# A change to a kernel

A Trainium2 kernel in Tile for eight cores. Each change is traced through the code before it is run; then its result is given, and at the end why.

## The inputs

From the reference program:

~~~python
D_MODEL = 1024
BATCH = 1
SEQ = 512
DEPTH = 1
D_PLE = 256
N_ATTN_HEADS = 8
HEAD_DIM = 64
D_ATTN = N_ATTN_HEADS * HEAD_DIM
N_GMLP_GROUPS = 8
GMLP_GROUP_DIM = 64
D_GMLP = N_GMLP_GROUPS * GMLP_GROUP_DIM
D_MIX = D_ATTN + D_GMLP
D_IN_PROJ = 3 * D_ATTN + 2 * D_GMLP
D_FF = 4 * D_MODEL
MOBA_BLOCK = 256
MOBA_TOPK = 3
Q_CHUNK = 128
GMLP_CHUNK = 128
ROPE_THETA = 500000.0
ROPE_DIM = HEAD_DIM // 4
NORM_EPS = 1e-6
NEG_INF = -1e30
kernel_name = "hymba_moba_gmlp_hybrid_layer"
_drawn_inputs = setup_float32
def setup_float32(seed: int = 0) -> dict:
    key = jax.random.key(0)
    ks = jax.random.split(key, 20)
    f32 = jnp.float32
    def nrm(k, shape, scale):
        return jax.random.normal(k, shape, f32) * scale
    def gain(k, shape):
        return 1.0 + 0.05 * jax.random.normal(k, shape, f32)
    return {
        "x": jax.random.normal(ks[0], (BATCH, SEQ, D_MODEL), f32),
        "p": jax.random.normal(ks[1], (DEPTH, BATCH, SEQ, D_PLE), f32),
        "mix_pre_g": gain(ks[2], (DEPTH, D_MODEL)),
        "w_in": nrm(ks[3], (DEPTH, D_MODEL, D_IN_PROJ), D_MODEL ** -0.5),
        "gmlp_ln_g": gain(ks[4], (DEPTH, D_GMLP)),
        "gmlp_ln_b": nrm(ks[5], (DEPTH, D_GMLP), 0.02),
        "w_s": nrm(ks[6], (DEPTH, N_GMLP_GROUPS, GMLP_CHUNK, GMLP_CHUNK), GMLP_CHUNK ** -0.5),
        "b_s": 1.0 + 0.1 * jax.random.normal(ks[7], (DEPTH, N_GMLP_GROUPS, GMLP_CHUNK), f32),
        "attn_out_g": gain(ks[8], (DEPTH, D_ATTN)),
        "gmlp_out_g": gain(ks[9], (DEPTH, D_GMLP)),
        "w_o": nrm(ks[10], (DEPTH, D_MIX, D_MODEL), D_MIX ** -0.5),
        "mix_post_g": gain(ks[11], (DEPTH, D_MODEL)),
        "mlp_pre_g": gain(ks[12], (DEPTH, D_MODEL)),
        "w_up": nrm(ks[13], (DEPTH, D_MODEL, D_FF), D_MODEL ** -0.5),
        "w_down": nrm(ks[14], (DEPTH, D_FF, D_MODEL), D_FF ** -0.5),
        "mlp_post_g": gain(ks[15], (DEPTH, D_MODEL)),
        "w_ple": nrm(ks[16], (DEPTH, D_PLE, D_MODEL), D_PLE ** -0.5),
        "w_ple_gate": nrm(ks[17], (DEPTH, D_MODEL, D_MODEL), D_MODEL ** -0.5),
        "b_ple_gate": nrm(ks[18], (DEPTH, D_MODEL), 0.02),
        "ple_post_g": gain(ks[19], (DEPTH, D_MODEL)),
    }
def setup_float32(seed=0):
    import zlib
    import numpy as np
    out = dict(_drawn_inputs(seed))
    spreads = {}
    factors = {}
    for name, (base, spread) in spreads.items():
        noise = np.random.default_rng([zlib.crc32(name.encode()), seed]).standard_normal(out[name].shape)
        drawn = base * np.exp(spread * noise) if base else spread * noise
        out[name] = __import__('jax').numpy.asarray(drawn.astype(out[name].dtype))
    for name, factor in factors.items():
        out[name] = (out[name] * factor).astype(out[name].dtype)
    return out
def setup_inputs():
    return {k: jnp.asarray(v).astype(jnp.bfloat16) for k, v in setup_float32(0).items()}
~~~

## The kernel

This version passes the check below. Lines that stand in the diff are not repeated here, as marked.

~~~python
import numpy as np
import ml_dtypes
from concourse import mybir
import concourse.bass as bass
F32 = mybir.dt.float32
BF = mybir.dt.bfloat16
AF = mybir.ActivationFunctionType
ALU = mybir.AluOpType
AX = mybir.AxisListType
W8 = ("core_a", "core_b", "hbm")
G8 = [list(range(8))]
EPS = 1e-6
NEG = -1e30
def input_shard_spec():
    return {
        "gmlp_ln_g": (None, W8),
        "gmlp_ln_b": (None, W8),
        "w_s": (None, W8, None, None),
        "b_s": (None, W8, None),
        "w_up": (None, None, W8),
        "w_down": (None, W8, None),
    }
def _tables():
    pos = np.arange(512, dtype=np.float32)
    half = 8
    inv = np.float32(500000.0) ** (-np.arange(half, dtype=np.float32) / np.float32(half))
    ang = pos[:, None] * inv[None, :].astype(np.float32)
    cos, sin = np.cos(ang), np.sin(ang)
    c16 = np.concatenate([cos, cos], 1).reshape(4, 128, 16).transpose(1, 0, 2)
    s16 = np.concatenate([-sin, sin], 1).reshape(4, 128, 16).transpose(1, 0, 2)
    i = np.arange(128)
    quad = (i[:, None] % 32 == i[None, :] % 32).astype(np.float32)
    f32 = np.concatenate([c16.reshape(128, 64), s16.reshape(128, 64), quad], 1).astype(np.float32)
    ident = np.eye(128, dtype=np.float32)
    cmask = np.where(i[None, :] <= i[:, None], 0.0, NEG).astype(np.float32)
    tril_t = (i[:, None] <= i[None, :]).astype(np.float32)
    sel = np.zeros((128, 2, 32), np.float32)
    for r in range(8):
        for k in range(16):
            for m in range(2):
                sel[r * 16 + k, m, m * 16 + k] = 1
    ind = np.zeros((128, 2), np.float32)
    ind[:64, 0] = 1
    ind[64:, 1] = 1
    ones = np.zeros((128, 64), np.float32)
    ones[0] = 1
    qind = np.zeros((128, 128), np.float32)
    for q in range(4):
        qind[q, q * 32:(q + 1) * 32] = 1
    b16 = np.concatenate([cmask, tril_t, sel.reshape(128, 64), ones, ind, qind], 1).astype(ml_dtypes.bfloat16)
    return f32, b16, ident.astype(ml_dtypes.bfloat16)
def kernel(tc, ins, outs):
    nc = tc.nc
    out = outs[0]
    V, S, P, T, SP = nc.vector, nc.scalar, nc.gpsimd, nc.tensor, nc.sync
    f32np, b16np, idnp = _tables()
    f32d = nc.inline_tensor(f32np, name="tab_f32")
    b16d = nc.inline_tensor(b16np, name="tab_b16")
    idd = nc.inline_tensor(idnp, name="tab_id")
    E = mybir.EngineType
    with tc.sbuf_pool(name="sb", bufs=1) as sb, tc.psum_pool(name="ps", bufs=1) as psp:
        def st(shape, dt, name, bufs=1):
            return sb.tile(shape, dt, name=name, bufs=bufs)
        def pa(shape=(128, 512), dt=F32):
            return psp.tile(list(shape), dt, name="pa", tag="pa", bufs=4)
# ... lines 66 to 78 stand in the diff
        bsr = st([1, 128], BF, "bsr")
        G4 = st([4, 4, 256], BF, "G4")
        xr = st([64, 1024], BF, "xr")
        psb = st([64, 256], BF, "psb")
        wo = st([128, 8, 1024], BF, "wo")
        wup = st([128, 8, 512], BF, "wup")
# ... lines 85 to 132 stand in the diff
        def load_psb():
            for i in range(2):
                SP.dma_start(out=psb[i * 32:(i + 1) * 32, :], in_=ins["p"][0, 0, bass.ds(pid_s * 32 + i * 256, 32), :])
        def load_ple():
            V.memset(wple[:, :, 0:1], 0.0)
            for k in range(2):
                SP.dma_start(out=wple[:, k, :], in_=ins["w_ple"][0, k * 128:(k + 1) * 128, :])
        def load_wgt(k):
            V.memset(wgt[:, k, 0:1], 0.0)
            SP.dma_start(out=wgt[:, k, :], in_=wgtv[:, k, :])
        wz = st([128, 512], BF, "wz")
        V.memset(wz[:], 0.5)
        ident = ident_t[:]
        cmask = cb[:, 0:128]
        trilt = cb[:, 128:256]
        sel = cb[:, 256:320].rearrange("p (m c) -> p m c", m=2)
        ones1 = cb[0:1, 320:384]
        ind = cb[:, 384:386]
        qind = cb[0:4, 386:514]
        C16 = cf[:, 0:64].rearrange("p (c o d) -> p c o d", c=4, o=1)
        S16 = cf[:, 64:128].rearrange("p (c o d) -> p c o d", c=4, o=1)
        quad = cf[:, 128:256]
        nhalf = st([128, 4], F32, "nhalf")
        V.memset(nhalf[:], -0.5)
        H = range(2)
        st_src = [st([128, 2, 6], F32, f"st_src{i}") for i in H]
        st_all = [st([128, 8, 2, 6], F32, f"st_all{i}") for i in H]
        mixT = [st([128, 256], BF, f"mixT{i}") for i in H]
        mixA = [st([128, 8, 32], BF, f"mixA{i}") for i in H]
        hTm = [st([128, 8, 32], BF, f"hTm{i}") for i in H]
        hTa = [st([128, 8, 8, 32], BF, f"hTa{i}") for i in H]
        part = [st([128, 1024], BF, f"part{m}") for m in range(4)]
        pall = [st([128, 1024], BF, f"pall{m}") for m in range(4)]
        ob = [st([128, 256], BF, f"ob{i}") for i in H]
        oall = [st([128, 8, 256], BF, f"oall{i}") for i in H]
        opieces = {0: ((0, 128),), 1: tuple((q * 32, q * 32 + 32) for q in range(4))}
        so = [t[:] for t in st_all + mixA + hTa + pall] + [oall[i][a:b] for i in H for a, b in opieces[i]]
        with tc.collective(replica_groups=G8, shared_outs=so, sems=len(so)) as cc, \
                tc.manual_schedule(engines={E.PE, E.DVE, E.Activation}):
            sem_it = iter(cc.sems)
            def bcast(dst, src, **kw):
                sm = next(sem_it)
                inc = cc.remote_dma_broadcast_einops(dst, src, remote_sem=sm, **kw)
                return sm, inc
            def warm(n, wp=None):
                if wp is None:
                    wp = pa()[:]
                for _ in range(n):
                    T.matmul(wp, lhsT=wz[:, 0:wp.shape[0]], rhs=wz[:, 0:wp.shape[1]], start=True, stop=True)
            def v2(name, w=1, dt=F32):
                return [st([128, w], dt, f"{name}{i}") for i in H]
# ... lines 184 to 195 stand in the diff
                jk = st([128, 1024], BF, "jk", bufs=2)
                acc = ssx[c // 2][:, c % 2:c % 2 + 1]
                if eng is S:
                    S.activation(jk[:], xs[c][:], AF.Square, accum_out=acc)
                else:
                    eng.scalar_tensor_tensor(jk[:], xs[c][:], 1.0, xs[c][:], ALU.mult, ALU.mult, accum_out=acc)
            def x_tr(c):
# ... lines 203 to 241 stand in the diff
            def qk_tr(i):
# ... lines 243 to 254 stand in the diff
                sp = sps[c] = pa()
                qT = qkT[c // 2][:, 0, (c % 2) * 128:(c % 2 + 1) * 128]
                lo = 0
                if c >= 2:
                    T.matmul(sp[:, 0:256], lhsT=qT, rhs=qkT[0][:, 1, :], start=True, stop=False)
                    lo = 256
                n = (c + 1) * 128
                T.matmul(sp[:, lo:n], lhsT=qT, rhs=qkT[c // 2][:, 1, 0:n - lo], start=(c < 2), stop=False)
                T.matmul(sp[:, c * 128:n], lhsT=ident, rhs=cmask, start=False, stop=True)
            prs = [st([128, 512], BF, f"pr{c}") for c in range(4)]
            pTs = [st([128, 4, 128], BF, f"pT{c}") for c in range(4)]
            nms = [st([128, 1], F32, f"nms{c}") for c in range(4)]
            rss = [st([128, 1], F32, f"rss{c}") for c in range(4)]
            ris = [st([128, 1], F32, f"ris{c}") for c in range(4)]
            def mx(c):
                V.tensor_reduce(nms[c][:], sps[c][:, 0:(c + 1) * 128], AX.X, ALU.max, negate=True)
            def ex(c):
                n = (c + 1) * 128
                S.activation(prs[c][:, 0:n], sps[c][:, 0:n], AF.Exp, bias=nms[c][:, 0:1], accum_out=rss[c][:])
            def psc(c, eng):
                n = (c + 1) * 128
                V.reciprocal(ris[c][:], rss[c][:])
                eng.tensor_scalar(prs[c][:, 0:n], prs[c][:, 0:n], ris[c][:, 0:1], None, ALU.mult)
            def ptr(c, cp):
                pps = pt([128, 4, 128])
# ... lines 280 to 302 stand in the diff
            vg = [st([128, 2, 64], BF, f"vg{i}") for i in H]
            def aggr(i):
                for j in H:
                    V.bn_aggr(mv[i][:, j, :], st_all[i][:, :, j, :])
                V.tensor_scalar(lv[i][:], mv[i][:, :, 1], EPS, None, ALU.add)
# ... lines 308 to 329 stand in the diff
                    T.matmul(gp[:], lhsT=qind, rhs=G4[:, j, :], start=True, stop=True)
                    S.copy(grow[j][:], gp[:])
                else:
                    i = j - 3
                    xp = pa([128, 256])
                    for q in range(4):
                        T.matmul(xp[q * 32:(q + 1) * 32, :], lhsT=ident[0:64, i * 32:(i + 1) * 32], rhs=xr[:, q * 256:(q + 1) * 256],
                                 start=True, stop=True)
                    S.copy(xmy[i][:], xp[:])
            mixG = [st([128, 8, 32], BF, f"mixG{i}") for i in H]
            sq = [st([128, 8, 32], BF, f"sq{i}") for i in H]
            mrag, rag = v2("mrag", 2), v2("rag", 2)
# ... lines 342 to 347 stand in the diff
            jv = st([128, 256], BF, "jv")
            def quad_sum(ss):
                pp = pm([128, 1])
# ... lines 351 to 360 stand in the diff
                for r in range(8):
                    for q in range(4):
                        T.matmul(rps[q * 32:(q + 1) * 32, :], lhsT=sq[i][:, r, :], rhs=ind, start=(r == 0), stop=(r == 7))
                V.tensor_scalar(mrag[i][:], rps[:], 1.0 / 512, EPS, ALU.mult, ALU.add)
                P.tensor_tensor(rag[i][:], mrag[i][:], nhalf[:, 0:2], ALU.pow)
            def wo_mm(i):
                psA[i], psB[i] = pa([128, 256]), pa([128, 256])
                for r in range(8):
                    for q in range(4):
                        for b, ps in ((0, psA[i]), (1, psB[i])):
                            T.matmul(ps[q * 32:(q + 1) * 32, :], lhsT=mixG[i][b * 64:(b + 1) * 64, r, :],
                                     rhs=wo[b * 64:(b + 1) * 64, r, q * 256:(q + 1) * 256], start=(r == 0), stop=(r == 7))
            def wo_b(i):
                S.activation(o1[i][:], psA[i][:], AF.Copy, scale=rag[i][:, 0:1])
                V.scalar_tensor_tensor(o[i][:], psB[i][:], rag[i][:, 1:2], o1[i][:], ALU.mult, ALU.add)
                V.scalar_tensor_tensor(jv[:], o[i][:], 1.0, o[i][:], ALU.mult, ALU.mult, accum_out=ss1[i][:])
                P.tensor_tensor(og[i][:], o[i][:], grow[0][:], ALU.mult)
            def wo_c(i):
                pp = quad_sum(ss1[i][:])
                V.tensor_scalar(m1[i][:], pp[:], 1.0 / 1024, EPS, ALU.mult, ALU.add)
                P.tensor_tensor(r1[i][:], m1[i][:], nhalf[:, 0:1], ALU.pow)
            def wo_d(i):
                V.scalar_tensor_tensor(h1b[i][:], og[i][:], r1[i][:, 0:1], xmy[i][:], ALU.mult, ALU.add)
                hps = pt([128, 2, 4, 32])
                for j in range(2):
# ... lines 386 to 391 stand in the diff
                V.scalar_tensor_tensor(h1[i][:], og[i][:], r1[i][:, 0:1], xmy[i][:], ALU.mult, ALU.add)
                V.scalar_tensor_tensor(jv[:], h1[i][:], 1.0, h1[i][:], ALU.mult, ALU.mult, accum_out=ss2[i][:])
            def h1_b(i):
                pp = quad_sum(ss2[i][:])
                V.tensor_scalar(t2_[i][:], pp[:], 1.0 / 1024, EPS, ALU.mult, ALU.add)
                V.scalar_tensor_tensor(e2[i][:], t2_[i][:], EPS, t2_[i][:], ALU.mult, ALU.mult)
            ple = v2("ple_", 256)
            pTt = st([128, 2, 64], BF, "pTt")
            ffT = st([128, 4, 4, 8, 16], BF, "ffT")
            def ple_tr():
                ppt = pt([128, 2, 64])
                for k in range(2):
                    T.transpose(ppt[:, k, :], psb[:, k * 128:(k + 1) * 128], ident[0:64, 0:64])
                V.tensor_copy(pTt[:], ppt[:])
            def ple_proj(i):
                plp = pa([128, 256])
                for k in range(2):
                    for q in range(4):
                        T.matmul(plp[q * 32:(q + 1) * 32, :], lhsT=pTt[:, k, i * 32:(i + 1) * 32], rhs=wple[:, k, q * 256:(q + 1) * 256],
                                 start=(k == 0), stop=(k == 1))
                S.activation(ple[i][:], plp[:], AF.Copy, scale=0.5)
            def up(i, f):
                ups = pa([128, 256])
                for k in range(8):
                    T.matmul(ups[:], lhsT=wup[:, k, f * 128:(f + 1) * 128], rhs=hTa[i][:, :, k, :], start=(k == 0), stop=(k == 7))
                rl1 = st([128, 256], F32, "relu", bufs=2)
                S.activation(rl1[:], ups[:], AF.Relu)
                rv = rl1[:].rearrange("p (r m k) -> p m r k", r=8, m=2)
                V.tensor_tensor(ffT[:, f, i * 2:i * 2 + 2], rv, rv, ALU.mult)
            def down(m, h):
                dn = pa()
                for f in range(4):
                    T.matmul(dn[:], lhsT=ffT[:, f, m].rearrange("p r k -> p (r k)"),
                             rhs=wdn[:, f, h * 512:(h + 1) * 512], start=(f == 0), stop=(f == 3))
                (V.tensor_copy if h == 0 else S.copy)(part[m][:, h * 512:(h + 1) * 512], dn[:])
# ... lines 427 to 467 stand in the diff
            def p_fin(i):
                pp = quad_sum(ss4[i][:])
                V.tensor_scalar(m4[i][:], pp[:], 1.0 / 1024, EPS, ALU.mult, ALU.add)
                P.tensor_tensor(r4[i][:], m4[i][:], nhalf[:, 0:1], ALU.pow)
                V.scalar_tensor_tensor(ob[i][:], tg[i][:], r4[i][:, 0:1], h2[i][:], ALU.mult, ALU.add)
                ov = out[0].rearrange("(i R r) (q f) -> i q r R f", R=8, i=2, q=4)
                sent = []
                for a, b in opieces[i]:
                    sent.append(bcast(oall[i][a:b], ob[i][a:b], repeat="R p f -> S p R f"))
                for (a, b), (sm, inc) in zip(opieces[i], sent):
                    cc.wait_inc(sm, inc, acquire=[oall[i][a:b]])
# ... lines 479 to 636 stand in the diff
~~~

## The check

Each version is built for the chip and then run in the instruction-level simulator with its race detector on. The run must end, and the outputs must be finite and agree with the reference within bounds. A version can fail by a data race, a semaphore race, a deadlock, NaN or inf, wrong values, a read of memory that it has not written, or a refusal by the build. The simulator fills memory that was never written with NaN and refuses most reads of bytes that still belong to an earlier tile. Tile gives a tile its slot at its first write; tiles of one tag take their slots in the order in which the code first writes them, while other ready work may be reordered; a deadlock over slots is found when the kernel is built. The race detector takes semaphore waits and drains, with what follows from them, as order. Queue order serves between TensorE's matmuls and transposes, except in the row-tile case below; on another engine it does not order a compute instruction's write after an earlier compute instruction's read, whatever the distance. It also counts as data races, when nothing orders them, two engines on one PSUM bank and 32-partition quadrant, reads included; two matmuls from different row tiles of one tiling mode into one bank and quadrant; and two Pool instructions in which different Q7 cores both read or both write the same 16 partitions, the cores being counted from each operand's start partition. A wait on an engine's compute instruction covers its earlier compute instructions. Most reads of SBUF or PSUM bytes last written under another tensor's name are refused, padding included.

## Change 1, to the kernel above

~~~diff
--- before.py
+++ after.py
@@ -66,13 +66,15 @@
         def pt(shape, dt=BF):
             return psp.tile(list(shape), dt, name="pt", tag="pt", bufs=2)
         def pm(shape, dt=F32):
-            return psp.tile(list(shape), dt, name="pm", tag="pm", bufs=2)
+            return psp.tile(list(shape), dt, name="pm", tag="pm", bufs=1)
+        def po(shape, dt=F32):
+            return psp.tile(list(shape), dt, name="po", tag="po", bufs=1)
         xs = [st([128, 1024], BF, f"x{c}") for c in range(4)]
         win = st([128, 8, 5, 64], BF, "win")
         ident_t = st([128, 128], BF, "ident")
         cb = st([128, 514], BF, "cb")
         cf = st([128, 256], F32, "cf")
-        gst = st([24, 128], BF, "gst")
+        gst = st([32, 128], BF, "gst")
         ws = st([128, 128], BF, "ws")
         lng = st([128, 64], BF, "lng")
         lnb = st([128, 64], BF, "lnb")
@@ -85,48 +87,49 @@
         wdn = st([128, 4, 1024], BF, "wdn")
         wple = st([128, 2, 1024], BF, "wple")
         wgt = st([128, 8, 1024], BF, "wgt")
-        S.preload_act_table(AF.Gelu)
         def load_x(eng, c):
             eng.dma_start(out=xs[c][:], in_=ins["x"][0, c * 128:(c + 1) * 128, :])
+        S.dma_start(out=ident_t[:], in_=idd[:])
         load_x(SP, 0)
-        S.dma_start(out=ident_t[:], in_=idd[:])
-        SP.dma_start(out=gst[0:8, :], in_=ins["mix_pre_g"][0].rearrange("(k p) -> k p", p=128))
         load_x(S, 1)
+        S.preload_act_table(AF.Gelu)
+        P.dma_start(out=gst[0:8, :], in_=ins["mix_pre_g"][0].rearrange("(k p) -> k p", p=128))
         pid_s = SP.partition_id()
         w5 = ins["w_in"][0].rearrange("(kt p) (b h d) -> p kt b h d", p=128, b=5, h=8)
-        for kt in range(8):
-            SP.dma_start(out=win[:, kt],
-                         in_=w5[:, kt, :, bass.ds(pid_s, 1), :].rearrange("p b o d -> p b (o d)"))
+        for a, b in ((0, 2), (2, 4), (4, 6), (6, 8)):
+            SP.dma_start(out=win[:, a:b],
+                         in_=w5[:, a:b, :, bass.ds(pid_s, 1), :].rearrange("p k b o d -> p k b (o d)"))
         SP.dma_start(out=cf[:], in_=f32d[:])
         load_x(SP, 2)
         SP.dma_start(out=cb[:], in_=b16d[:])
+        SP.dma_start(out=ws[:], in_=ins["w_s"][0, 0])
         load_x(SP, 3)
-        SP.dma_start(out=ws[:], in_=ins["w_s"][0, 0])
         P.dma_start(out=lnb[:], in_=ins["gmlp_ln_b"][0:1, :].broadcast_to([128, 64]))
         P.dma_start(out=bsr[:], in_=ins["b_s"][0, 0:1, :])
         P.dma_start(out=lng[:], in_=ins["gmlp_ln_g"][0:1, :].broadcast_to([128, 64]))
         P.dma_start(out=gst[16:24, 0:64], in_=ins["attn_out_g"][0].rearrange("(k p) -> k p", p=64))
         P.dma_start(out=gst[16:24, 64:128], in_=ins["gmlp_out_g"][0].rearrange("(k p) -> k p", p=64))
+        P.dma_start(out=gst[24:32, :], in_=ins["mlp_post_g"][0].rearrange("(k p) -> k p", p=128))
         P.dma_start(out=gst[8:16, :], in_=ins["mlp_pre_g"][0].rearrange("(k p) -> k p", p=128))
         for j, nm_ in enumerate(("mix_post_g", "mlp_post_g", "ple_post_g", "b_ple_gate")):
             P.dma_start(out=G4[:, j, :], in_=ins[nm_][0].rearrange("(q f) -> q f", q=4))
         wov = ins["w_o"][0].rearrange("(b r d) n -> b d r n", b=2, d=64)
         def load_wo(b, r):
             SP.dma_start(out=wo[b * 64:(b + 1) * 64, r:r + 2, :], in_=wov[b, :, r:r + 2, :])
-        load_wo(0, 0)
-        load_wo(1, 0)
-        for i in range(2):
-            SP.dma_start(out=xr[i * 32:(i + 1) * 32, :], in_=ins["x"][0, bass.ds(pid_s * 32 + i * 256, 32), :])
-        for r in range(2, 8, 2):
+        def load_wo2(r):
+            V.memset(wo[:, r:r + 2, 0:1], 0.0)
             load_wo(0, r)
             load_wo(1, r)
+        def load_xr():
+            V.memset(xr[:, 0:1], 0.0)
+            for i in range(2):
+                SP.dma_start(out=xr[i * 32:(i + 1) * 32, :], in_=ins["x"][0, bass.ds(pid_s * 32 + i * 256, 32), :])
         wupv = ins["w_up"][0].rearrange("(k p) n -> p k n", p=128)
         wdnv = ins["w_down"][0].rearrange("(k p) n -> p k n", p=128)
         wgtv = ins["w_ple_gate"][0].rearrange("(k p) n -> p k n", p=128)
-        def load_wup():
-            for k in range(0, 8, 2):
-                V.memset(wup[:, k:k + 2, 0:1], 0.0)
-                SP.dma_start(out=wup[:, k:k + 2, :], in_=wupv[:, k:k + 2, :])
+        def load_wup(k):
+            V.memset(wup[:, k:k + 2, 0:1], 0.0)
+            SP.dma_start(out=wup[:, k:k + 2, :], in_=wupv[:, k:k + 2, :])
         def load_wdn(f):
             V.memset(wdn[:, f, 0:1], 0.0)
             SP.dma_start(out=wdn[:, f, :], in_=wdnv[:, f, :])
@@ -184,12 +187,11 @@
             ssx = v2("ssx", 2)
             ms = v2("ms", 2)
             rx = v2("rx", 2)
-            A = [st([128, 320], BF, f"A{c}") for c in range(4)]
+            A = [st([128, 2, 320], BF, f"A{i}") for i in H]
             qkT = [st([64, 2, 256], BF, f"qkT{i}") for i in H]
             uT = [st([128, 256], BF, f"uT{i}") for i in H]
             xT = [st([128, 8, 128], BF, f"xT{c}") for c in range(4)]
-            gT_ps = pm([128, 24], BF)
-            gT = st([128, 24], F32, "gT")
+            gT = st([128, 32], F32, "gT")
             pj = {}
             tpx = {}
             def x_sq(c, eng):
@@ -203,39 +205,33 @@
                 tpx[c] = pt([128, 8, 128])
                 for k in range(8):
                     T.transpose(tpx[c][:, k, :], xs[c][:, k * 128:(k + 1) * 128], ident)
-            def x_cp(c, cp, a=0, b=8):
-                cp(xT[c][:, a:b, :], tpx[c][:, a:b, :])
+            def x_cp(c, a=0, b=8):
+                V.tensor_tensor(xT[c][:, a:b, :], tpx[c][:, a:b, :],
+                                gT[:, a:b].rearrange("p (k o) -> p k o", o=1).broadcast_to([128, b - a, 128]), ALU.mult)
             def x_r(i):
                 V.tensor_scalar(ms[i][:], ssx[i][:], 1.0 / 1024, EPS, ALU.mult, ALU.add)
                 P.tensor_tensor(rx[i][:], ms[i][:], nhalf[:, 0:2], ALU.pow)
-            def fold(k):
-                V.tensor_scalar(win[:, k, 0, :], win[:, k, 0, :], gT[:, k:k + 1], 0.125, ALU.mult, ALU.mult)
-                V.tensor_scalar(win[:, k, 1:5, :], win[:, k, 1:5, :], gT[:, k:k + 1], None, ALU.mult)
             def proj(ks, cs):
                 for k in ks:
                     for c in cs:
                         T.matmul(pj[c][:], lhsT=xT[c][:, k, :], rhs=win[:, k].rearrange("p b d -> p (b d)"),
                                  start=(k == 0), stop=(k == 7))
             def evac(c):
-                V.tensor_scalar(A[c][:, 0:192], pj[c][:, 0:192], rx[c // 2][:, c % 2:c % 2 + 1], None, ALU.mult)
+                V.tensor_scalar(A[c // 2][:, c % 2, 0:192], pj[c][:, 0:192], rx[c // 2][:, c % 2:c % 2 + 1], None, ALU.mult)
             def gelu(c):
-                S.activation(A[c][:, 192:320], pj[c][:, 192:320], AF.Gelu, scale=rx[c // 2][:, c % 2:c % 2 + 1])
-            def rope(c):
-                qk = A[c][:, 0:128].rearrange("p (b d) -> p b d", b=2)
-                t1 = st([128, 2, 16], F32, "t1", bufs=4)
-                t2 = st([128, 2, 16], F32, "t2", bufs=4)
-                return [
-                    lambda: V.tensor_tensor(t1[:], qk[:, :, 0:16], C16[:, c].broadcast_to([128, 2, 16]), ALU.mult),
-                    lambda: V.tensor_tensor(t2[:, :, 0:8], qk[:, :, 8:16], S16[:, c, :, 0:8].broadcast_to([128, 2, 8]), ALU.mult),
-                    lambda: V.tensor_tensor(t2[:, :, 8:16], qk[:, :, 0:8], S16[:, c, :, 8:16].broadcast_to([128, 2, 8]), ALU.mult),
-                    lambda: V.tensor_tensor(qk[:, :, 0:16], t1[:], t2[:], ALU.add)]
-            def rope2(i):
-                a, b = rope(2 * i), rope(2 * i + 1)
-                for f in a[:3] + b[:3] + a[3:] + b[3:]:
-                    f()
+                S.activation(A[c // 2][:, c % 2, 192:320], pj[c][:, 192:320], AF.Gelu, scale=rx[c // 2][:, c % 2:c % 2 + 1])
+            def rope(i):
+                qk = A[i][:, :, 0:128].rearrange("p c (b d) -> p c b d", b=2)
+                t1 = st([128, 2, 2, 16], F32, "t1", bufs=2)
+                t2 = st([128, 2, 2, 16], F32, "t2", bufs=2)
+                cs = slice(2 * i, 2 * i + 2)
+                V.tensor_tensor(t1[:], qk[:, :, :, 0:16], C16[:, cs].broadcast_to([128, 2, 2, 16]), ALU.mult)
+                V.tensor_tensor(t2[:, :, :, 0:8], qk[:, :, :, 8:16], S16[:, cs, :, 0:8].broadcast_to([128, 2, 2, 8]), ALU.mult)
+                V.tensor_tensor(t2[:, :, :, 8:16], qk[:, :, :, 0:8], S16[:, cs, :, 8:16].broadcast_to([128, 2, 2, 8]), ALU.mult)
+                V.tensor_tensor(qk[:, :, :, 0:16], t1[:], t2[:], ALU.add)
             def stats(i):
                 for j in H:
-                    V.bn_stats(st_src[i][:, j, :], A[2 * i + j][:, 256:320])
+                    V.bn_stats(st_src[i][:, j, :], A[i][:, j, 256:320])
                 sm, inc = bcast(st_all[i][:].rearrange("p r c s -> p r (c s)"), st_src[i][:].rearrange("p c s -> p (c s)"),
                                 repeat="R p f -> S p R f")
                 cc.wait_inc(sm, inc, acquire=[st_all[i][:]])
@@ -243,12 +239,15 @@
                 qps = pt([64, 2, 2, 128])
                 for j in H:
                     for b in H:
-                        T.transpose(qps[:, b, j, :], A[2 * i + j][:, b * 64:(b + 1) * 64], ident)
-                V.tensor_copy(qkT[i][:], qps[:].rearrange("p b j d -> p b (j d)"))
+                        T.transpose(qps[:, b, j, :], A[i][:, j, b * 64:(b + 1) * 64], ident)
+                V.tensor_scalar(qkT[i][:, 0, :], qps[:, 0].rearrange("p j d -> p (j d)"), 0.125, None, ALU.mult)
+                V.tensor_copy(qkT[i][:, 1, :], qps[:, 1].rearrange("p j d -> p (j d)"))
+            for i in H:
+                V.memset(uT[i][0:64, :], 1.0)
             def u_tr(i):
                 ups = pt([128, 2, 128])
                 for j in H:
-                    T.transpose(ups[64:128, j, :], A[2 * i + j][:, 192:256], ident)
+                    T.transpose(ups[64:128, j, :], A[i][:, j, 192:256], ident)
                 S.copy(uT[i][64:128, :], ups[64:128].rearrange("p j d -> p (j d)"))
             sps = {}
             def scores(c):
@@ -280,23 +279,22 @@
                 for k in range(c + 1):
                     T.transpose(pps[:, k, :], prs[c][:, k * 128:(k + 1) * 128], ident)
                 cp(pTs[c][:, 0:c + 1, :], pps[:, 0:c + 1, :])
-            psO, psG = {}, {}
+            psM = {}
             wsT = st([128, 128], BF, "wsT")
             def ws_prep():
                 wsT_ps = pt([128, 128])
                 T.transpose(wsT_ps[:], ws[:], ident)
                 V.tensor_tensor(wsT[:], wsT_ps[:], trilt, ALU.mult)
             def g_bias(i):
-                psO[i] = pm([128, 256])
-                psG[i] = pm([128, 256])
+                psM[i] = po([128, 256])
                 w2 = wsT[:].rearrange("p (o t) -> p o t", o=1).broadcast_to([128, 2, 128])
                 b2 = bsr[:].rearrange("p (o t) -> p o t", o=1).broadcast_to([1, 2, 128])
-                T.matmul(psG[i][64:128, :], lhsT=lnb[:], rhs=w2, start=True, stop=False)
-                T.matmul(psG[i][64:128, :], lhsT=ones1, rhs=b2, start=False, stop=False)
+                T.matmul(psM[i][64:128, :], lhsT=lnb[:], rhs=w2, start=True, stop=False)
+                T.matmul(psM[i][64:128, :], lhsT=ones1, rhs=b2, start=False, stop=False)
             def pv(c):
                 j = c % 2
                 for k in range(c + 1):
-                    T.matmul(psO[c // 2][0:64, j * 128:(j + 1) * 128], lhsT=A[k][:, 128:192], rhs=pTs[c][:, k, :], start=(k == 0), stop=(k == c))
+                    T.matmul(psM[c // 2][0:64, j * 128:(j + 1) * 128], lhsT=A[k // 2][:, k % 2, 128:192], rhs=pTs[c][:, k, :], start=(k == 0), stop=(k == c))
             mv = [st([128, 2, 2], F32, f"mv{i}") for i in H]
             lv, rl = v2("lv", 2), v2("rl", 2)
             vn = [st([128, 2, 64], BF, f"vn{i}") for i in H]
@@ -308,22 +306,21 @@
                 P.tensor_tensor(rl[i][:], lv[i][:], nhalf[:, 0:2], ALU.pow)
             def ln_apply(i):
                 for j in H:
-                    V.tensor_scalar(vn[i][:, j, :], A[2 * i + j][:, 256:320], mv[i][:, j, 0:1], rl[i][:, j:j + 1], ALU.subtract, ALU.mult)
+                    V.tensor_scalar(vn[i][:, j, :], A[i][:, j, 256:320], mv[i][:, j, 0:1], rl[i][:, j:j + 1], ALU.subtract, ALU.mult)
                 V.tensor_tensor(vg[i][:], vn[i][:], lng[:].rearrange("p (o d) -> p o d", o=1).broadcast_to([128, 2, 64]), ALU.mult)
             def g_mm(i):
                 for j in H:
-                    T.matmul(psG[i][64:128, j * 128:(j + 1) * 128], lhsT=vg[i][:, j, :], rhs=wsT[:], start=False, stop=(j == 1))
+                    T.matmul(psM[i][64:128, j * 128:(j + 1) * 128], lhsT=vg[i][:, j, :], rhs=wsT[:], start=False, stop=(j == 1))
             def mix_out(i):
-                S.copy(mixT[i][0:64, :], psO[i][0:64, :])
-                V.tensor_tensor(mixT[i][64:128, :], psG[i][64:128, :], uT[i][64:128, :], ALU.mult)
+                V.tensor_tensor(mixT[i][:], psM[i][:], uT[i][:], ALU.mult)
                 sm, inc = bcast(mixA[i][:], mixT[i][:].rearrange("p (s f) -> p s f", s=8), rearrange="R p S f -> S p R f")
                 cc.wait_inc(sm, inc, acquire=[mixA[i][:]])
             grow = [st([128, 256], F32, f"grow{j}") for j in range(3)]
             xmy = v2("xmy", 256)
             def gains():
-                gT_ps2 = pt([128, 24])
-                T.transpose(gT_ps2[:], gst[:], ident[0:24, 0:24])
-                V.tensor_copy(gT[:, 8:24], gT_ps2[:, 8:24])
+                gT_ps2 = pt([128, 32])
+                T.transpose(gT_ps2[:], gst[:], ident[0:32, 0:32])
+                V.tensor_copy(gT[:, 8:32], gT_ps2[:, 8:32])
             def rows(j):
                 if j < 3:
                     gp = pa([128, 256])
@@ -342,6 +339,7 @@
             psA, psB = {}, {}
             o1, o, og, h1 = v2("o1_", 256), v2("o_", 256), v2("og_", 256), v2("h1_", 256)
             h1b = v2("h1b_", 256, BF)
+            h1T = [st([128, 8, 32], BF, f"h1T{i}") for i in H]
             ss1, m1, r1 = v2("ss1_"), v2("m1_"), v2("r1_")
             ss2, t2_, e2 = v2("ss2_"), v2("tt2_"), v2("e2_")
             jq = st([128, 256], BF, "jq")
@@ -351,10 +349,7 @@
                 T.matmul(pp[:], lhsT=quad, rhs=ss, start=True, stop=True)
                 return pp
             def wo_a(i):
-                if i == 0:
-                    V.tensor_tensor(sq[i][:], mixA[i][:], mixA[i][:], ALU.mult)
-                else:
-                    S.activation(sq[i][:], mixA[i][:], AF.Square)
+                S.activation(sq[i][:], mixA[i][:], AF.Square)
                 V.tensor_tensor(mixG[i][:], mixA[i][:], gT[:, 16:24].rearrange("p (r o) -> p r o", o=1).broadcast_to([128, 8, 32]), ALU.mult)
             def wo_stat(i):
                 rps = pm([128, 2])
@@ -386,6 +381,7 @@
                     T.transpose(hps[:, j].rearrange("p q i -> p (q i)"), h1b[i][:, j * 128:(j + 1) * 128], ident)
                 V.tensor_tensor(hTm[i][:].rearrange("p (q j) i -> p q j i", j=2), hps[:].rearrange("p j q i -> p q j i"),
                                 gT[:, 8:16].rearrange("p (q j o) -> p q j o", q=4, o=1).broadcast_to([128, 4, 2, 32]), ALU.mult)
+                S.copy(h1T[i][:].rearrange("p (q j) i -> p q j i", j=2), hps[:].rearrange("p j q i -> p q j i"))
                 sm, inc = bcast(hTa[i][:].rearrange("p r k i -> p r (k i)"), hTm[i][:].rearrange("p k i -> p (k i)"), repeat="R p f -> S p R f")
                 cc.wait_inc(sm, inc, acquire=[hTa[i][:]])
             def h1_a(i):
@@ -427,41 +423,47 @@
             def send(m):
                 sm, inc = bcast(pall[m][:], part[m][:], rearrange="R (S i) f -> S (R i) f")
                 cc.wait_inc(sm, inc, acquire=[pall[m][:]])
-            yps, zps = {}, {}
+            yps, zps, yTp, zcp = {}, {}, {}, {}
             yg, h2, th, t4, tg = v2("yg_", 256), v2("h2_", 256), v2("th_", 256), v2("t4_", 256), v2("tg_", 256)
-            h2b = v2("h2b_", 256, BF)
-            h2T = [st([128, 8, 32], BF, f"h2T{i}") for i in range(2)]
+            zh, zc = v2("zh_", 256), v2("zc_", 256)
+            yT = [st([128, 8, 32], BF, f"yT{i}") for i in H]
             ss3, m3, s3, ss4, m4, r4 = v2("ss3_"), v2("m3_"), v2("s3_"), v2("ss4_"), v2("m4_"), v2("r4_")
-            def p_sum(i):
-                yp = yps[i] = pa([128, 256])
-                for mm in range(2):
+            def gate_mm(zp, lT, first):
+                for k in range(8):
                     for q in range(4):
-                        T.matmul(yp[q * 32:(q + 1) * 32, :], lhsT=sel[:, mm, :], rhs=pall[i * 2 + mm][:, q * 256:(q + 1) * 256],
-                                 start=(mm == 0), stop=(mm == 1))
-            def p_sq(i):
+                        T.matmul(zp[q * 32:(q + 1) * 32, :], lhsT=lT[:, k, :], rhs=wgt[:, k, q * 256:(q + 1) * 256],
+                                 start=(first and k == 0), stop=(k == 7))
+            def z_h(i):
+                zp = pa([128, 256])
+                T.matmul(zp[:], lhsT=qind, rhs=G4[:, 3, :], start=True, stop=False)
+                gate_mm(zp, h1T[i], False)
+                S.copy(zh[i][:], zp[:])
+            def y_tr(i, mm):
+                if mm == 0:
+                    yTp[i] = po([128, 8, 32])
+                    yps[i] = pt([128, 256], F32)
+                for k in range(8):
+                    T.matmul(yTp[i][:, k, mm * 16:(mm + 1) * 16], lhsT=pall[i * 2 + mm][:, k * 128:(k + 1) * 128],
+                             rhs=sel[:, mm, mm * 16:(mm + 1) * 16], start=True, stop=True)
+            def y_row(i, mm):
+                for q in range(4):
+                    T.matmul(yps[i][q * 32:(q + 1) * 32, :], lhsT=sel[:, mm, :], rhs=pall[i * 2 + mm][:, q * 256:(q + 1) * 256],
+                             start=(mm == 0), stop=(mm == 1))
+            def y_ev(i):
+                V.tensor_tensor(yT[i][:], yTp[i][:], gT[:, 24:32].rearrange("p (k o) -> p k o", o=1).broadcast_to([128, 8, 32]), ALU.mult)
+            def y_gate(i):
+                zcp[i] = pa([128, 256])
+                gate_mm(zcp[i], yT[i], True)
+            def y_norm(i):
                 S.activation(jq[:], yps[i][:], AF.Square, accum_out=ss3[i][:])
-                V.tensor_tensor(yg[i][:], yps[i][:], grow[1][:], ALU.mult)
-            def p_norm(i):
                 pp = quad_sum(ss3[i][:])
                 V.tensor_scalar(m3[i][:], pp[:], 1.0 / 1024, e2[i][:, 0:1], ALU.mult, ALU.add)
                 P.tensor_tensor(s3[i][:], m3[i][:], nhalf[:, 0:1], ALU.pow)
-                V.scalar_tensor_tensor(h2b[i][:], yg[i][:], s3[i][:, 0:1], h1[i][:], ALU.mult, ALU.add)
-            def p_tr(i):
-                hps = pt([128, 2, 4, 32])
-                for j in range(2):
-                    T.transpose(hps[:, j].rearrange("p q i -> p (q i)"), h2b[i][:, j * 128:(j + 1) * 128], ident)
-                V.tensor_copy(h2T[i][:].rearrange("p (q j) i -> p q j i", j=2), hps[:].rearrange("p j q i -> p q j i"))
+                V.tensor_tensor(yg[i][:], yps[i][:], grow[1][:], ALU.mult)
                 V.scalar_tensor_tensor(h2[i][:], yg[i][:], s3[i][:, 0:1], h1[i][:], ALU.mult, ALU.add)
-            def p_bias(i):
-                zp = zps[i] = pa([128, 256])
-                T.matmul(zp[:], lhsT=qind, rhs=G4[:, 3, :], start=True, stop=False)
-            def p_gate(i):
-                for k in range(8):
-                    for q in range(4):
-                        T.matmul(zps[i][q * 32:(q + 1) * 32, :], lhsT=h2T[i][:, k, :], rhs=wgt[:, k, q * 256:(q + 1) * 256],
-                                 start=False, stop=(k == 7))
             def p_sig(i):
-                S.activation(th[i][:], zps[i][:], AF.Tanh, scale=0.5)
+                V.scalar_tensor_tensor(zc[i][:], zcp[i][:], s3[i][:, 0:1], zh[i][:], ALU.mult, ALU.add)
+                S.activation(th[i][:], zc[i][:], AF.Tanh, scale=0.5)
                 V.scalar_tensor_tensor(t4[i][:], th[i][:], 1.0, ple[i][:], ALU.add, ALU.mult)
                 S.activation(jq[:], t4[i][:], AF.Square, accum_out=ss4[i][:])
                 V.tensor_tensor(tg[i][:], t4[i][:], grow[2][:], ALU.mult)
@@ -479,158 +481,179 @@
                     for q in range(a // 32, b // 32):
                         (SP if q % 2 == 0 or i == 0 else S).dma_start(out=ov[i, q], in_=oall[i][q * 32:(q + 1) * 32])
             pj[0], pj[1] = pa([128, 320]), pa([128, 320])
-            warm(6, pj[0][:])
-            T.transpose(gT_ps[:, 0:8], gst[0:8, :], ident[0:8, 0:8])
-            V.tensor_copy(gT[:, 0:8], gT_ps[:, 0:8])
+            wq = pa()
+            warm(5, wq[:])
+            gT_ps = pt([128, 8])
+            T.transpose(gT_ps[:], gst[0:8, :], ident[0:8, 0:8])
+            V.tensor_copy(gT[:, 0:8], gT_ps[:])
             for c in H:
                 x_sq(c, S)
                 x_tr(c)
-                warm(1, pj[0][:])
-                x_cp(c, V.tensor_copy)
+                warm(1, wq[:])
+            x_cp(0, 0, 4)
+            x_cp(0, 4, 8)
+            proj(range(2), [0])
+            warm(1, wq[:])
+            x_cp(1, 0, 4)
             x_r(0)
-            warm(2, pj[0][:])
-            for k in range(8):
-                fold(k)
-                proj([k], [0, 1])
+            x_cp(1, 4, 8)
+            proj(range(2), [1])
+            warm(1, wq[:])
+            for k in range(2, 8, 2):
+                proj(range(k, k + 2), [0])
+                proj(range(k, k + 2), [1])
+                warm(1, wq[:])
             evac(0)
             gelu(0)
             evac(1)
             gelu(1)
+            x_sq(2, S)
             S.preload_act_table(AF.Exp)
-            rope2(0)
+            x_tr(2)
+            rope(0)
             qk_tr(0)
             stats(0)
+            load_wo2(0)
+            load_xr()
             scores(0)
             scores(1)
-            x_tr(2)
             u_tr(0)
-            ws_prep()
-            g_bias(0)
+            x_cp(2, 0, 4)
             mx(0)
             ex(0)
             mx(1)
+            load_wo2(2)
             ex(1)
-            x_sq(2, S)
-            aggr(0)
-            x_cp(2, V.tensor_copy, 0, 4)
+            x_tr(3)
+            x_sq(3, S)
+            ws_prep()
             psc(0, V)
             psc(1, V)
+            load_wo2(4)
             ptr(0, V.tensor_copy)
             ptr(1, V.tensor_copy)
+            g_bias(0)
+            aggr(0)
+            x_cp(2, 4, 8)
+            pj[2], pj[3] = pa([128, 320]), pa([128, 320])
             pv(0)
             pv(1)
             ln_apply(0)
             g_mm(0)
+            proj(range(8), [2])
             mix_out(0)
-            load_wup()
-            load_wdn(0)
-            x_cp(2, S.copy, 4, 8)
-            x_sq(3, S)
+            load_wo2(6)
+            load_wup(0)
+            load_wup(2)
             S.preload_act_table(AF.Gelu)
+            x_r(1)
+            x_cp(3)
+            proj(range(8), [3])
             gains()
-            x_tr(3)
-            x_r(1)
-            x_cp(3, V.tensor_copy)
-            pj[2], pj[3] = pa([128, 320]), pa([128, 320])
-            proj(range(8), [2])
             rows(0)
             rows(3)
-            wo_a(0)
             evac(2)
             gelu(2)
+            wo_a(0)
+            evac(3)
+            gelu(3)
+            rope(1)
+            load_wup(4)
+            load_wup(6)
             wo_stat(0)
             wo_mm(0)
-            proj(range(8), [3])
-            wo_b(0)
-            evac(3)
-            gelu(3)
-            S.preload_act_table(AF.Exp)
-            wo_c(0)
-            rope2(1)
-            wo_d(0)
-            for f in range(1, 4):
-                load_wdn(f)
-            load_psb()
-            load_ple()
             qk_tr(1)
             stats(1)
+            load_wdn(0)
+            load_wdn(1)
+            wo_b(0)
+            S.preload_act_table(AF.Exp)
             scores(2)
+            wo_c(0)
             scores(3)
+            wo_d(0)
+            load_wdn(2)
             u_tr(1)
             mx(2)
             ex(2)
             mx(3)
             ex(3)
+            psc(2, V)
+            psc(3, V)
+            load_wdn(3)
+            ptr(2, S.copy)
+            ptr(3, V.tensor_copy)
             g_bias(1)
+            aggr(1)
+            pv(2)
+            pv(3)
+            ln_apply(1)
+            g_mm(1)
+            mix_out(1)
+            load_psb()
+            load_ple()
+            h1_a(0)
             rows(1)
             rows(2)
             rows(4)
-            aggr(1)
-            psc(2, V)
-            psc(3, V)
-            ptr(2, S.copy)
             up(0, 0)
-            ptr(3, V.tensor_copy)
-            pv(2)
-            pv(3)
-            ln_apply(1)
+            h1_b(0)
             up(0, 1)
-            g_mm(1)
-            mix_out(1)
-            h1_a(0)
-            up(0, 2)
-            load_wgt(0)
-            up(0, 3)
-            h1_b(0)
-            load_wgt(1)
             wo_a(1)
             wo_stat(1)
             wo_mm(1)
+            wo_b(1)
+            load_wgt(0)
+            load_wgt(1)
+            up(0, 2)
+            wo_c(1)
+            up(0, 3)
+            wo_d(1)
             load_wgt(2)
-            wo_b(1)
+            h1_a(1)
             down(0, 0)
+            h1_b(1)
             load_wgt(3)
-            wo_c(1)
+            load_wgt(4)
             down(0, 1)
             send(0)
-            wo_d(1)
-            load_wgt(4)
+            load_wgt(5)
             down(1, 0)
-            load_wgt(5)
-            ple_tr()
             down(1, 1)
             send(1)
-            h1_a(1)
             load_wgt(6)
             load_wgt(7)
+            up(1, 0)
+            up(1, 1)
+            ple_tr()
             ple_proj(0)
             ple_proj(1)
-            up(1, 0)
-            h1_b(1)
-            up(1, 1)
-            p_sum(0)
-            p_sq(0)
             up(1, 2)
-            p_norm(0)
             up(1, 3)
-            p_bias(0)
-            p_tr(0)
+            z_h(0)
+            y_tr(0, 0)
+            y_row(0, 0)
+            y_tr(0, 1)
+            y_row(0, 1)
+            y_ev(0)
             down(2, 0)
             down(2, 1)
             send(2)
+            y_norm(0)
             down(3, 0)
             down(3, 1)
             send(3)
-            p_gate(0)
+            z_h(1)
+            y_gate(0)
             p_sig(0)
-            p_sum(1)
-            p_sq(1)
-            warm(2)
-            p_norm(1)
-            p_bias(1)
+            y_tr(1, 0)
+            y_row(1, 0)
             p_fin(0)
-            warm(3)
-            p_tr(1)
-            p_gate(1)
+            warm(4)
+            y_tr(1, 1)
+            y_row(1, 1)
+            y_ev(1)
+            y_gate(1)
+            y_norm(1)
             p_sig(1)
             p_fin(1)
~~~

### Trace

1. The diff, hunk by hunk.
 - Tags: `pm` drops to bufs=1, new `po` has bufs=1; `pa` 4 and `pt` 2 stay. `gst` grows to 32 rows.
 - Loads: `win` comes in four DMAs of two k each; `gst[24:32]` takes `mlp_post_g`; `wo`, `xr` and `wup` loads become helpers opened by a `V.memset`.
 - `A` becomes two tiles [128,2,320]; `gT` has 32 columns; `gT_ps` moves into a `pt` tile.
 - `x_cp` multiplies by gT on DVE and `fold` goes; `rope` handles a pair; `qk_tr` scales q by 0.125; `uT[0:64]` is set to 1.0.
 - `psO` and `psG` merge into `psM` (tag `po`); `mix_out` is one product.
 - `wo_a` is always on S; `wo_d` also writes `h1T`.
 - The tail becomes `z_h`, `y_tr`, `y_row`, `y_ev`, `y_gate`, `y_norm`, `p_sig`, using `zh`, `zc`, `yT`.
 - The call sequence is reordered throughout.

2. PSUM banks: 4 `pa` + 2 `pt` + 1 `pm` + 1 `po` = 8 banks. The largest `pt` tile is [128,8,128] bf16 = 2048 bytes, one bank; `yps` as F32 [128,256] is 1024 bytes, and `yTp` is 8*32*4 = 1024 bytes. All fit.

3. Does one bank for `psM` damage an accumulation? `g_bias` starts on partitions 64:128, quadrants 2 and 3. `pv(0)` and `pv(1)` start on partitions 0:64, quadrants 0 and 1. The Trainium skill's page on PSUM says a first matmul clears bits over the bank in the quadrants it writes, so the bias bits survive for `g_mm`. `pv(1)` with start clears quadrants 0 and 1 only after the columns of `pv(0)` are complete. The product in `mix_out` reads all 128 partitions, with `uT[0:64]` at 1.0, so the upper half equals the old copy. Sound.

4. Do the gains keep their values? Before, win row k was scaled by gT[:, k], and q also by 0.125. Now xT carries gT, and 0.125 is applied after the rotation, which is linear. `gains` transposes [32,128] with `ident[0:32,0:32]`, giving columns 8:32. Rows 24:32 hold `mlp_post_g` as (k p), so column 24+k is feature k*128+p. All four row ranges of `gst` are loaded before that transpose in program order. Closed.

5. Is the new gate algebra right? h2 = yg*s3 + h1, hence z = s3*(yg@W) + (h1@W + b). `y_tr` contracts `pall` with `sel[:, mm, mm*16:(mm+1)*16]`, putting row mm*16+k of feature chunk k on its columns. `yT` multiplies by gT[:, 24:32], and `wgt[:, k]` has the same feature order. `h1T` uses the (q j) order, which is feature // 128. The bias matmul in `z_h` starts all quadrants and `gate_mm` adds with start False; `y_gate` starts each quadrant at k=0. Values agree.

6. Is each weight loaded before its reader? `load_wo2(0..6)` precede `wo_mm(0)`, `load_xr` precedes `rows(3)`, all `load_wup` precede `up(0, 0)`, and `load_wgt(0..7)` precede `z_h(0)`. Each DMA overwrites a memset cell and is ordered by the tile dependency. The `win` source now has four dimensions (p, k, b, d); the Trainium skill does not say what number of dimensions a DMA may carry, so nothing rests on that.

7. The `pt` tag, two slots, must be counted through the new sequence. First writes in code order: `gT_ps`, tpx[0], tpx[1], tpx[2], qps(0), ups(0), tpx[3], wsT_ps, pps(0), pps(1).
 - `gT_ps` takes slot A, tpx[0] slot B. The copy to gT frees A, so tpx[1] takes A.
 - `x_cp(0, ...)` and `x_cp(1, ...)` free B and A. tpx[2] from `x_tr(2)` takes one, say B.
 - qps(0) takes A, freed after the two DVE ops in `qk_tr(0)`. ups(0) takes A, freed by the `S.copy` in `u_tr(0)`.

8. Who frees B? tpx[2] has two readers: `x_cp(2, 0, 4)`, called after `u_tr(0)`, and `x_cp(2, 4, 8)`, called only after `aggr(0)`. Until the second, B is held. Next comes `x_tr(3)`: tpx[3] takes A, whose only reader is `x_cp(3)`, after `x_r(1)`. So from `x_tr(3)` both slots hold x transposes.

9. What asks next? `ws_prep()` calls `wsT_ps = pt([128, 128])` and `T.transpose(wsT_ps[:], ws[:], ident)`. That needs a third live slot. It can get B only after `x_cp(2, 4, 8)` on DVE. The order there is: `V.tensor_tensor(wsT[:], wsT_ps[:], trilt, ALU.mult)`, `psc(0, V)`, `psc(1, V)`, the memset of `load_wo2(4)`, the two copies of `ptr`, `aggr(0)`, then `x_cp(2, 4, 8)`.

10. Could DVE run `x_cp(2, 4, 8)` early? Its data have been ready since `x_tr(2)`. But the block is opened with `tc.manual_schedule(engines={E.PE, E.DVE, E.Activation})`, which names DVE and PE, so both are taken to follow the written order. DVE then stands at the wsT product, waiting for the PE transpose; PE waits for a `pt` slot; the slot waits for a later DVE instruction. That is a cycle. Even past `ws_prep`, `ptr(0, V.tensor_copy)` and `ptr(1, V.tensor_copy)` each need a `pt` tile before `x_cp(2, 4, 8)`.

11. Did the earlier order avoid this? There, `x_cp(2, S.copy, 4, 8)` stood before `x_tr(3)`, so only one slot was held across `ws_prep` and `ptr`. The change moves `x_tr(3)` ahead of the second half of `x_cp(2)`, and that turns one held slot into two.

12. Remaining tags in brief. `pa`: pj[0], pj[1], `wq` and the score tiles are freed before pj[2] and pj[3] are first written, by `evac`, `gelu`, `ex` and the last `warm`. `po`: psM[0], psM[1], yTp[0], yTp[1] each end at a DVE read before the next writer. `pm` holds one short tile at a time. The late `pt` tiles (ple_tr, yps) find slots.

13. Weighing: the arithmetic, `psM` sharing and load order hold up on the printed lines. The fault met first is the slot cycle at `ws_prep`: two `pt` slots, tpx[2] and tpx[3] in both, and the freeing read behind the waiter on DVE. It holds for any timing under a fixed DVE order, and slot deadlocks are found at build time. Forecast: deadlock.

Verdict before the run: it deadlocks (chance of passing: 8 in 100).

### Result

The version deadlocked.

~~~text
concourse.bass_interp.DeadlockException: Deadlock detected!
Tile pt_432 (needed by I-433, InstMatmult from kernel.py::286) is waiting for a slot of tag 'pt' (without tag= or offset=, a tile's tag is its name) of pool 'ps' (bufs=2); all of that tag's slots are held by pt_371, pt_421.
If the tiles on a line above must be live at the same time, raise bufs= for their tag or give some of them another tag.
Core 0, ins I-434, InstTensorTensor from kernel.py::287 deadlocked waiting for instruction I-433, InstMatmult from kernel.py::286 to complete in instruction I-434
Core 0, ins I-435, InstReciprocal from kernel.py::275 deadlocked waiting for instruction I-434, InstTensorTensor from kernel.py::287 to start in instruction I-435
Core 0, ins I-436, InstTensorScalarPtr from kernel.py::276 deadlocked waiting for instruction I-435, InstReciprocal from kernel.py::275 to complete in instruction I-436
Core 0, ins I-437, InstReciprocal from kernel.py::275 deadlocked waiting for instruction I-436, InstTensorScalarPtr from kernel.py::276 to start in instruction I-437
Core 0, ins I-438, InstTensorScalarPtr from kernel.py::276 deadlocked waiting for instruction I-437, InstReciprocal from kernel.py::275 to complete in instruction I-438
Core 0, ins I-439, InstMemset from kernel.py::120 deadlocked waiting for instruction I-438, InstTensorScalarPtr from kernel.py::276 to start in instruction I-439
Core 0, ins I-440, InstDMACopy from kernel.py::118 deadlocked waiting for instruction I-439, InstMemset from kernel.py::120 to complete in instruction I-440
Core 0, ins I-441, InstDMACopy from kernel.py::118 deadlocked waiting for instruction I-439, InstMemset from kernel.py::120 to complete in instruction I-441
Core 0, ins I-443, InstMatmult from kernel.py::280 deadlocked waiting for instruction I-436, InstTensorScalarPtr from kernel.py::276 to complete in instruction I-443
Core 0, ins I-443, InstMatmult from kernel.py::280 deadlocked waiting for inst
~~~

## Trying a fix

Steps 8 to 10 found it. `pt_432` is `wsT_ps`, written by I-433; I-434 is the wsT product; `pt_371` and `pt_421` are tpx[2] and tpx[3]. The repair frees tpx[2] before `ws_prep()`: `x_cp(2, 4, 8)` moves there. The message is cut at I-443.

~~~diff
--- before.py
+++ after.py
@@ -527,4 +527,5 @@
             x_tr(3)
             x_sq(3, S)
+            x_cp(2, 4, 8)
             ws_prep()
             psc(0, V)
@@ -535,5 +536,4 @@
             g_bias(0)
             aggr(0)
-            x_cp(2, 4, 8)
             pj[2], pj[3] = pa([128, 320]), pa([128, 320])
             pv(0)
~~~

The moved copy needs only tpx[2] and gT, both ready by then, so it frees one slot while tpx[3] keeps the other. `wsT_ps`, pps(0) and pps(1) then use the free slot in turn, each ended by a DVE read that stands before the next need. No tile is added. The risk is a second fault that the deadlock hid, in the four-dimensional `win` load or the new tail; the counts recounted for `pa`, `po` and `pm` show none. Chance of passing: 85 in 100.

The patched version was refused by the build.

~~~text
ValueError: Unable to balance aps with more than 3 dims for APs win_104 and w_in with shapes [128, 10, 1, 64] and [128, 2, 5, 64]; aps [[2560, 128], [64, 10], [1, 1], [1, 64]] and [[2560, 128], [327680, 2], [512, 5], [1, 64]]
Generated at kernel.py:100
ant_traceback:   File "test.py", line 543, in test_kernel
_ret = kernel(tc, ins, outs)
File "kernel.py", line 100, in kernel
SP.dma_start(out=win[:, a:b],
I-128:  SP DMACopy out=[sym_ap(win_104), R64[SP_bcreg0_lo:SP_bcreg0_hi]] in=[sym_ap(w_in), R64[SP_bcreg0_lo:SP_bcreg0_hi]] queue=qSPDynamicHW mode=Copy oob_is_err=True cce_op=AluOpType.bypass single_packet=False ant_dge_precooked=False  update:S[DMAHW3_88]+=16 layer=timed_kernel
~~~

### A second try, on top of the first

The slot deadlock is gone: the run now ends in a build refusal that it hid, at the `win` load of change 1. Step 6 left its dimension count open. The message names `win_104` and `w_in` and says that aps with more than 3 dims cannot be balanced. On the source side, stepping k costs 327680 elements (128 rows of 2560), b steps 512, d steps 1, and p steps 2560. Five blocks of 512 make 2560, not 327680, so k and b do not merge and four dims remain; the destination's [64, 10] does not help. The two-k slice `w5[:, a:b, ...]` set it off. A repair has to leave each DMA at most three dims on each side after merging; one k per DMA does so, with p, b and d. The printed `wo`, `wup`, `wdn` and `xr` loads have at most three dims.

~~~diff
--- before.py
+++ after.py
@@ -98,6 +98,7 @@
         w5 = ins["w_in"][0].rearrange("(kt p) (b h d) -> p kt b h d", p=128, b=5, h=8)
         for a, b in ((0, 2), (2, 4), (4, 6), (6, 8)):
-            SP.dma_start(out=win[:, a:b],
-                         in_=w5[:, a:b, :, bass.ds(pid_s, 1), :].rearrange("p k b o d -> p k b (o d)"))
+            for kt in range(a, b):
+                SP.dma_start(out=win[:, kt],
+                             in_=w5[:, kt, :, bass.ds(pid_s, 1), :].rearrange("p b o d -> p b (o d)"))
         SP.dma_start(out=cf[:], in_=f32d[:])
         load_x(SP, 2)
~~~

Each load is now the form that passed before change 1, with dims p, b and d, and the eight loads still cover k 0 to 7 once, in order. `proj` reads `win` only after them. The SP queue carries four more DMAs than in the refused version, and no memory is added. The remaining risk is a third fault in the merged `psM`, `rope` or the new tail, which no run has reached; their engine operands stay within partition plus three free dims. Chance of passing: 83 in 100.

The patched version passed the check.

The patched version passed, so the run confirms both repairs together, in the simulator and not on a chip. It cures both faults. It gives up the two-k `win` loads and the later place of `x_cp(2, 4, 8)`. Calling `x_tr(3)` after that copy would also free a slot. The last cause says "Step 6 left its dimension count open"; step 6 counted four and left only the limit open.

## Why change 1 failed

Tag `pt` has `bufs=2`, and a tile keeps its slot until its last use, which for the `pt` tiles here is a read. In the kernel before the change, `x_cp(2, S.copy, 4, 8)` stood before `x_tr(3)`, so `ws_prep` and `ptr` always had one slot.

The second rule comes from the build's refusal: the two sides of a DMA must balance within three dims, after steps that continue each other are merged. Before the change each `win` load took one `kt`, so its source had only p, b and d.

On a chip. The build stops while the instructions are being ordered, so no program exists and nothing reaches a chip.

On a chip. The build refuses the `win` load too, so no program exists and nothing reaches a chip. The build stops while the instructions are being ordered, so no program exists and nothing reaches a chip.

The trace in hindsight. The forecast was right, for the true cause. Step 8 decided it by counting both slots as held from `x_tr(3)` on; step 9 found the third request in `ws_prep`, and step 10 closed the cycle through DVE order. Step 1 is inexact in two places: only the square in `wo_a` is now always on S, while its product into `mixG` stays on DVE, and `load_wup` was already a helper with a `V.memset`, which now takes one pair of `k` per call. Step 5 writes `k` both for the row within a group of 16 and for the feature chunk; in `y_tr` the two are independent, and each chunk receives all 16 rows of group `mm`. Step 10 took it that DVE keeps the written order; I-435 waiting for I-434 to start bears that out. Step 6 counted four dimensions in the `win` source and rested nothing on them. That was a second fault, hidden by the deadlock, and the run after the first try showed it. The values of steps 3 to 5 and the later slot counts of step 12 were not reached by the first run; the patched version keeps those lines and passed the check.

To carry over. When a reordering moves a tile's first write ahead of another tile's last read under one tag, count the live slots at each later request, and see whether the read that frees a slot stands behind the waiter on an engine whose order is fixed by hand. When a DMA takes in one more index, count the dims that remain after merging on each side.
